# A change to a kernel

A Trainium2 kernel in Tile. Each change is traced through the code before it is run; then its result is given, and at the end why.

## The inputs

From the reference program:

~~~python
D_MODEL = 1024
BATCH = 1
SEQ = 256
DEPTH = 2
GRID_W = 64
CTX_LEN = 256
HEAD_DIM = 128
N_Q_HEADS = 8
N_KV_HEADS = 2
Q_PER_KV = N_Q_HEADS // N_KV_HEADS
ATTN_WIDTH = N_Q_HEADS * HEAD_DIM
KV_WIDTH = N_KV_HEADS * HEAD_DIM
WINDOW = 128
BLOCK = 128
BAND = BLOCK + 2 * WINDOW
N_FREQ = HEAD_DIM // 4
ROPE_BASE = 10000.0
D_RNN = D_MODEL
N_RNN_BLOCKS = 8
RNN_BLOCK_W = D_RNN // N_RNN_BLOCKS
CONV_W = 4
CONV_LEFT = 2
LRU_C = 8.0
N_BRANCH = 2
D_FF = ((8 * D_MODEL + 3 * 256 - 1) // (3 * 256)) * 256
IN_SIZES = (D_RNN, D_RNN, ATTN_WIDTH, KV_WIDTH, KV_WIDTH, N_BRANCH * D_MODEL)
IN_WIDTH = sum(IN_SIZES)
MOD_CHUNKS = 6
EPS = 1e-6
NEG_INF = -1e30
kernel_name = 'hybrid_rglru_swa_diffusion_block'
_drawn_inputs = setup_inputs
def setup_inputs(seed: int = 0) -> dict:
    key = jax.random.key(seed)
    ks = jax.random.split(key, 24)
    f32 = jnp.float32
    def nrm(k, shape, scale):
        return jax.random.normal(k, shape, f32) * scale
    L = DEPTH
    a0 = jax.random.uniform(ks[15], (L, 2, D_RNN), f32, 0.9, 0.999)
    return {
        'x': nrm(ks[0], (BATCH, SEQ, D_MODEL), 1.0),
        'c': nrm(ks[1], (BATCH, D_MODEL), 1.0),
        'ctx': nrm(ks[2], (BATCH, CTX_LEN, D_MODEL), 1.0),
        'c_ctx': nrm(ks[3], (D_MODEL,), 1.0),
        'w_mod': nrm(ks[4], (L, D_MODEL, MOD_CHUNKS * D_MODEL), 0.5 * D_MODEL ** -0.5),
        'b_mod': nrm(ks[5], (L, MOD_CHUNKS * D_MODEL), 0.02),
        'g_mix_pre': 1.0 + nrm(ks[6], (L, D_MODEL), 0.02),
        'g_mix_post': 1.0 + nrm(ks[7], (L, D_MODEL), 0.02),
        'g_ffn_pre': 1.0 + nrm(ks[8], (L, D_MODEL), 0.02),
        'g_ffn_post': 1.0 + nrm(ks[9], (L, D_MODEL), 0.02),
        'w_in': nrm(ks[10], (L, D_MODEL, IN_WIDTH), D_MODEL ** -0.5),
        'conv_w': nrm(ks[11], (L, CONV_W, D_RNN), CONV_W ** -0.5),
        'conv_b': nrm(ks[12], (L, D_RNN), 0.02),
        'lru_wa': nrm(ks[13], (L, 2, N_RNN_BLOCKS, RNN_BLOCK_W, RNN_BLOCK_W), RNN_BLOCK_W ** -0.5),
        'lru_ba': nrm(ks[14], (L, 2, D_RNN), 0.02),
        'lru_wx': nrm(ks[16], (L, 2, N_RNN_BLOCKS, RNN_BLOCK_W, RNN_BLOCK_W), RNN_BLOCK_W ** -0.5),
        'lru_bx': nrm(ks[17], (L, 2, D_RNN), 0.02),
        'lru_lam': jnp.log(a0) - jnp.log1p(-a0),
        'attn_sink': nrm(ks[18], (L, N_Q_HEADS), 0.5),
        'w_o_rnn': nrm(ks[19], (L, D_RNN, D_MODEL), D_RNN ** -0.5),
        'w_o_attn': nrm(ks[20], (L, ATTN_WIDTH, D_MODEL), ATTN_WIDTH ** -0.5),
        'w_out': nrm(ks[21], (L, D_MODEL, D_MODEL), D_MODEL ** -0.5),
        'w_ffn_in': nrm(ks[22], (L, D_MODEL, 2 * D_FF), D_MODEL ** -0.5),
        'w_ffn_out': nrm(ks[23], (L, D_FF, D_MODEL), D_FF ** -0.5),
    }
def setup_inputs(seed=0):
    import zlib
    import numpy as np
    out = dict(_drawn_inputs(seed))
    spreads = {}
    factors = {'g_mix_pre': 5.113,
     'g_mix_post': 6.603,
     'g_ffn_pre': 5.045,
     'g_ffn_post': 6.941,
     'lru_ba': 8.0,
     'lru_bx': 8.0,
     'attn_sink': 8.0}
    for name, (base, spread) in spreads.items():
        noise = np.random.default_rng([zlib.crc32(name.encode()), seed]).standard_normal(out[name].shape)
        drawn = base * np.exp(spread * noise) if base else spread * noise
        out[name] = jnp.asarray(drawn.astype(out[name].dtype))
    for name, factor in factors.items():
        out[name] = (out[name] * factor).astype(out[name].dtype)
    return out
~~~

## The kernel

This version passes the check below. Parts that the changes do not touch are left out, as marked.

~~~python
import math
from contextlib import ExitStack
import concourse.bass as bass
import concourse.tile as tile
from concourse import mybir
from concourse._compat import with_exitstack
F32 = mybir.dt.float32
F32R = mybir.dt.float32r
BF16 = mybir.dt.bfloat16
AF = mybir.ActivationFunctionType
ALU = mybir.AluOpType
AX = mybir.AxisListType
PSUM = bass.MemoryType.PSUM
P = 128
D = 1024
KD = 8
S = 256
T = 512
L = 2
NH = 8
NKV = 2
HD = 128
FF = 2816
NF = FF // P
GRID_W = 64
SCALE = HD ** -0.5
EPS = 1e-6
FF_PARTS = ((0, 6), (6, 14), (14, 22))
VEC = {}
# ... lines 30 to 41 left out
NVEC = _off
XR, GR, Q, K_, V_, GA, GB = 0, 8, 16, 24, 26, 28, 36
def layer_units(l):
    def col(sa, a, sb, b):
        return ("col", l, sa, a, sb, b)
# ... lines 47 to 78 left out
def unit_width(u):
    if u[0] == "lru":
        return 1024
    if u[0] == "row":
        return u[4] * 512
    return 2048
UNITS = layer_units(0) + layer_units(1)
MOD_CHUNKS = [(0, 2), (0, 3), (0, 4), (0, 5), (1, 0), (1, 1), (1, 2), (1, 3), (1, 4), (1, 5)]
class Unit:
    def __init__(self, his, los):
        self.his = his
        self.los = los
    def hi(self, off, n):
        s, o = divmod(off, 1024)
        return self.his[s][:, o:o + n]
    def lo(self, off, n):
        s, o = divmod(off, 1024)
        return self.los[s][:, o:o + n]
@with_exitstack
def tile_hybrid_block(ctx: ExitStack, tc: tile.TileContext, xin, wstream, mod_start, mod_stream,
                      vec, g_mix_post, g_ffn_post, b_mod, sink, consts, out):
    nc = tc.nc
    ctx.enter_context(tc.manual_schedule(engines={mybir.EngineType.PE, mybir.EngineType.SP}))
    V, A, G, PE = nc.vector, nc.scalar, nc.gpsimd, nc.tensor
    cst = ctx.enter_context(tc.tile_pool(name="cst", bufs=1))
    wl = ctx.enter_context(tc.tile_pool(name="wl", bufs=3))
    wh = ctx.enter_context(tc.tile_pool(name="wh", bufs=4))
    tp = ctx.enter_context(tc.tile_pool(name="tp", bufs=31))
    up = ctx.enter_context(tc.tile_pool(name="up", bufs=9))
    sm = ctx.enter_context(tc.tile_pool(name="sm", bufs=24))
    pm = ctx.enter_context(tc.tile_pool(name="pm", bufs=4, space=PSUM))
    pa = ctx.enter_context(tc.tile_pool(name="pa", bufs=4, space=PSUM))
    uid = [0]
    def nm(s):
        uid[0] += 1
        return f"{s}{uid[0]}"
    def tt(shape, dt=F32):
        return tp.tile(shape, dt, tag="T", name=nm("t"))
    def pair():
        return tt([P, 2, T], F32R)
    parts = {}
    def piece(key, per, shape, dt):
        t, i = parts.get(key, (None, per))
        if i == per:
            t, i = tt([P, per] + shape, dt), 0
        parts[key] = (t, i + 1)
        return t[:, i]
    def pairn(n, key):
        return pair() if n == T else piece(key, 2, [2, n], F32R)
    def gate_tile(n, key):
        return piece((key, n), 2 * T // n, [n], F32)
    def ut(shape, dt=F32):
        return up.tile(shape, dt, tag="U", name=nm("u"))
    def col(n=1, dt=F32):
        return sm.tile([P, n], dt, tag=f"c{n}", name=nm("c"))
    def mmb():
        return pm.tile([P, T], F32, tag="mm", name=nm("pm"))
    def auxb(shape=(P, T)):
        return pa.tile(list(shape), F32, tag="aux", name=nm("pa"))
    KO = (0, 2, 1, 3, 4, 6, 5, 7)
    def hi_copy(eng, dst, src):
        if eng == "A":
            A.copy(dst, src)
        else:
            V.tensor_copy(dst, src)
    def lo_sub(eng, dst, src, hi):
        (G if eng == "G" else V).tensor_tensor(out=dst, in0=src, in1=hi.bitcast(F32), op=ALU.subtract)
    def split_psum(ps_ap, hi_ap, lo_ap):
        A.copy(hi_ap, ps_ap)
        lo_sub("V", lo_ap, ps_ap, hi_ap)
    def split_sb(src, hi_ap, lo_ap, hi="V", lo="V"):
        hi_copy(hi, hi_ap, src)
        lo_sub(lo, lo_ap, src, hi_ap)
    def mm(o, w, x, start, stop):
        PE.matmul(o, lhsT=w, rhs=x, start=bool(start), stop=bool(stop))
    def mm3(o, ah, al, bh, bl, first, last):
        mm(o, ah, bh, first, False)
        mm(o, ah, bl, False, False)
        mm(o, al, bh, False, last)
# ... lines 158 to 160 left out
    hi_pat = ["A"]
    hi_n = [0]
    def dma_next():
        u = next(dma_units, None)
        if u is None:
            return
        w = unit_width(u)
        raw = wl.tile([P, 2048], F32, tag="wl", name=nm("wl"))
        nc.sync.dma_start(out=raw[:, :w],
                          in_=wstream[woff[0]:woff[0] + P * w].rearrange("(p w) -> p w", p=P))
        woff[0] += P * w
        raws.append((raw, w))
    part_units = []
    def split_half(big=False):
        if not part_units or part_units[-1][3]:
            if not raws:
                return
            raw, w = raws.pop(0)
            part_units.append([raw, w, Unit([], []), False, 0])
        p = part_units[-1]
        raw, w, u, _, s0 = p
        n = min(1024, w - s0)
        if big:
            hi, lo = tt([P, 1024], F32R), tt([P, 1024], F32R)
        else:
            hi = wh.tile([P, 1024], F32R, tag="wh", name=nm("wh"))
            lo = wh.tile([P, 1024], F32R, tag="wlo", name=nm("wlo"))
        hi_copy(hi_pat[0][hi_n[0] % len(hi_pat[0])], hi[:, :n], raw[:, s0:s0 + n])
        lo_sub("V", lo[:, :n], raw[:, s0:s0 + n], hi[:, :n])
        hi_n[0] += 1
        u.his.append(hi)
        u.los.append(lo)
        p[4] = s0 + n
        p[3] = p[4] >= w
    def split_next():
        split_half()
        if part_units and not part_units[-1][3]:
            split_half()
    def unit(presplit=True):
        if not part_units:
            split_half()
        if not part_units[0][3]:
            split_half()
        u = part_units.pop(0)[2]
        dma_next()
        if presplit and not part_units:
            split_next()
        return u
    def proj_into(ps, u, off, src, n0, n1):
        for k in range(KD):
            mm3(ps[:, n0:n1], u.hi(off + k * P, P), u.lo(off + k * P, P),
                src[k][:, 0, n0:n1], src[k][:, 1, n0:n1], k == 0, k == KD - 1)
    def proj_many(targets, src, n0, n1, k0=0, k1=KD):
        for k in range(k0, k1):
            for ps, u, off in targets:
                mm3(ps[:, n0:n1], u.hi(off + k * P, P), u.lo(off + k * P, P),
                    src[k][:, 0, n0:n1], src[k][:, 1, n0:n1], k == 0, k == KD - 1)
    def proj(u, off, src, n0, n1, bank=mmb):
        ps = bank()
        proj_into(ps, u, off, src, n0, n1)
        return ps
    vt = cst.tile([P, NVEC], F32, name="vt")
    nc.sync.dma_start(out=vt, in_=vec)
    ct = cst.tile([P, 1024], F32, name="ct")
    A.dma_start(out=ct, in_=consts)
    sk = cst.tile([P, 2, L * NH], F32, name="sk")
    A.dma_start(out=sk[:, 0, :], in_=sink.partition_broadcast(P))
# ... lines 228 to 231 left out
    negh = cst.tile([P, 1], F32, name="negh")
    G.memset(negh, -0.5)
    def vcol(key, i=0, n=1):
        return vt[:, VEC[key] + i:VEC[key] + i + n]
    def mean_sq(src):
        ss = col()
        junk = ut([P, D], BF16)
        A.activation(out=junk[:, :src.shape[-1]], in_=src, func=AF.Square, scale=D ** -0.5, accum_out=ss)
        return ss
    def rstd_of(s0, s1=None):
        ms = col()
        if s1 is None:
            V.tensor_scalar(out=ms, in0=s0, scalar1=EPS, scalar2=None, op0=ALU.add)
        else:
            V.scalar_tensor_tensor(out=ms, in0=s0, scalar=EPS, in1=s1, op0=ALU.add, op1=ALU.add)
        r = col()
        G.tensor_tensor(out=r, in0=ms, in1=negh, op=ALU.pow)
        return r
    def h_block(h, ft, c0, c1, ps, ab, lo):
        a, b = ab[:, 0, ft:ft + 1], ab[:, 1, ft:ft + 1]
        hi = h[ft][:, 0, c0:c1]
        A.activation(out=hi, in_=ps, func=AF.Identity, scale=a, bias=b)
        h32 = ut([P, S])[:, :c1 - c0]
        V.tensor_scalar(out=h32, in0=ps, scalar1=a, scalar2=b, op0=ALU.mult, op1=ALU.add)
        lo_sub(lo, h[ft][:, 1, c0:c1], h32, hi)
    def x_transposed(xn, ft, ps):
        for i, x in enumerate(xn):
            PE.transpose(ps[:, i * P:(i + 1) * P], x[:, ft * P:(ft + 1) * P], ident)
    sc_ = cst.tile([P, 16], F32, name="silu_c")
    A.activation(out=sc_, in_=vt[:, 0:16], func=AF.Silu)
    cmod = (sc_[:, 0:8], sc_[:, 8:16])
    chi = cst.tile([P, 16], F32R, name="chi")
    V.tensor_copy(chi, sc_)
    clo = cst.tile([P, 16], F32R, name="clo")
    lo_sub("V", clo, sc_, chi)
    st = tt([P, KD, 4, 32], F32R)
    for i, src in enumerate((chi[:, 0:8], chi[:, 8:16], clo[:, 0:8], clo[:, 8:16])):
        V.tensor_copy(st[:, :, i, :], src.unsqueeze(2).to_broadcast([P, KD, 32]))
    ab_t = {}
    def ab_of(key):
        if key not in ab_t:
            ab_t[key] = cst.tile([P, 2, 2, 8], F32, name=f"ab{key[0]}{key[1]}")
        return ab_t[key]
    mod_raw = []
    def start_dma(ft):
        raw = wl.tile([P, 2048], F32, tag="wl", name=nm("wl"))
        nc.sync.dma_start(out=raw, in_=mod_start[ft * P * 2048:(ft + 1) * P * 2048].rearrange("(p w) -> p w", p=P))
        mod_raw.append(raw)
    mod_hl = {}
    def start_split(ft):
        raw = mod_raw.pop(0)
        his, los = [], []
        for i in range(2):
            hi, lo = tt([P, 1024], F32R), tt([P, 1024], F32R)
            hi_copy("A", hi, raw[:, i * 1024:(i + 1) * 1024])
            lo_sub("V" if i == 0 or ft % 2 else "G", lo, raw[:, i * 1024:(i + 1) * 1024], hi)
            his.append(hi)
            los.append(lo)
        mod_hl[ft] = Unit(his, los)
    def start_mod(ft):
        u = mod_hl.pop(ft)
        ps = auxb((P, 2 * P))
        for k in range(KD):
            w = st[:, k].rearrange("p a b -> p (a b)")
            mm(ps, w, u.hi(k * 256, 256), k == 0, False)
            mm(ps, w, u.lo(k * 256, 256), False, k == KD - 1)
        row = ut([P, 2 * P])
        A.copy(row, ps)
        return row
    bsc = cst.tile([P, 8], F32, name="bsc")
    V.tensor_scalar(out=bsc, in0=vcol(("bmod", 0), 8, 8), scalar1=1.0, scalar2=None, op0=ALU.add)
    def start_ab(ft, row):
        ab = ab_of((0, 0))
        ps = auxb((P, 2, 4, 32))
        for ch in range(2):
            PE.transpose(ps[:, ch].rearrange("p a b -> p (a b)"), row[:, ch * P:(ch + 1) * P], ident)
        d = sm.tile([P, 2, 2], F32, tag="d22", name=nm("c"), bufs=3)
        e = sm.tile([P, 2, 2], F32, tag="e22", name=nm("c"), bufs=3)
        V.tensor_copy(e, ps[:, :, 2:4, 0])
        V.tensor_tensor(out=d, in0=ps[:, :, 0:2, 0], in1=e, op=ALU.add)
        V.tensor_scalar(out=ab[:, :, 1, ft], in0=d[:, 0, :], scalar1=vcol(("bmod", 0), ft), scalar2=None, op0=ALU.add)
        V.tensor_scalar(out=ab[:, :, 0, ft], in0=d[:, 1, :], scalar1=bsc[:, ft:ft + 1],
                        scalar2=vcol(("gmp", 0), ft), op0=ALU.add, op1=ALU.mult)
    def kv_step(uk, uv, psk, psv, src, k, halves):
        first, last = k == KO[0], k == KO[-1]
        for n0, n1 in halves:
            if uk:
                for g in range(NKV):
                    mm3(psk[g][:, n0:n1], uk.hi(g * 1024 + k * P, P), uk.lo(g * 1024 + k * P, P),
                        src[k][:, 0, n0:n1], src[k][:, 1, n0:n1], first, last)
            if uv:
                for t in range(n0 // P, n1 // P):
                    tok = slice(t * P, (t + 1) * P)
                    mm3(psv[t // 2][:, t % 2, :], src[k][:, 0, tok], src[k][:, 1, tok],
                        uv.hi(k * 256, 256), uv.lo(k * 256, 256), first and t % 2 == 0, last and t % 2 == 1)
# ... lines 327 to 338 left out
        V.tensor_scalar(out=x_t[t], in0=x_t[t], scalar1=r, scalar2=None, op0=ALU.mult)
    psk = [mmb() for _ in range(NKV)]
    psv = [pm.tile([P, 2, 2 * HD], F32, tag="mm", name=nm("pm")) for _ in range(2)]
    for i in range(KD + 3):
# ... lines 343 to 350 left out
        if i < 2:
            split_next()
        if 1 <= i <= KD:
            ft = i - 1
# ... lines 355 to 365 left out
    dma_next()
    split_next()
    V.tensor_scalar(out=sk[:, 1, :], in0=sk[:, 0, :], scalar1=-1.0, scalar2=None, op0=ALU.mult)
    bfc = cst.tile([P, 3, P], BF16, name="bfc")
# ... lines 370 to 372 left out
    ones_r = cst.tile([P, P], F32R, name="ones_r")
    V.tensor_copy(ones_r, ones)
    lam = vt[:, VEC["lam", 0]:VEC["lam", 0] + 32]
    lt = [cst.tile([P, 32], F32, name=f"lam{i}") for i in range(5)]
    e, z, z2, q_, nsp = lt
    nal = q_
    def softplus_table():
        V.tensor_scalar(out=nal, in0=lam, scalar1=-1.0, scalar2=None, op0=ALU.mult)
        V.tensor_tensor(out=nal, in0=nal, in1=lam, op=ALU.min)
        A.activation(out=e, in_=nal, func=AF.Exp)
        A.activation(out=z, in_=e, func=AF.Ln)
        V.tensor_tensor(out=z, in0=nal, in1=z, op=ALU.subtract)
        V.scalar_tensor_tensor(out=e, in0=z, scalar=1.0, in1=e, op0=ALU.add, op1=ALU.mult)
        V.tensor_scalar(out=z2, in0=e, scalar1=2.0, scalar2=None, op0=ALU.add)
        V.reciprocal(out=z2, in_=z2)
        V.tensor_tensor(out=z, in0=e, in1=z2, op=ALU.mult)
        V.tensor_tensor(out=z2, in0=z, in1=z, op=ALU.mult)
        V.tensor_scalar(out=q_, in0=z2, scalar1=1.0 / 17, scalar2=1.0 / 15, op0=ALU.mult, op1=ALU.add)
        for d in (13, 11, 9, 7, 5, 3, 1):
            V.tensor_tensor(out=q_, in0=q_, in1=z2, op=ALU.mult)
            V.tensor_scalar(out=q_, in0=q_, scalar1=1.0 / d, scalar2=None, op0=ALU.add)
        V.tensor_tensor(out=q_, in0=q_, in1=z, op=ALU.mult)
        V.tensor_scalar(out=z, in0=lam, scalar1=-1.0, scalar2=0.0, op0=ALU.mult, op1=ALU.max)
        V.scalar_tensor_tensor(out=z, in0=q_, scalar=2.0, in1=z, op0=ALU.mult, op1=ALU.add)
        V.tensor_scalar(out=nsp, in0=z, scalar1=-8.0, scalar2=None, op0=ALU.mult)
        V.tensor_scalar(out=e, in0=z, scalar1=4.0, scalar2=None, op0=ALU.mult)
# ... lines 399 to 404 left out
    def mod_dma():
        if mod_i[0] < len(pieces):
            i = mod_i[0]
            mod_i[0] += 1
            raw = tt([P, D])
            nc.sync.dma_start(out=raw, in_=mod_stream[i * P * D:(i + 1) * P * D].rearrange("(p w) -> p w", p=P))
            mod_q.append(raw)
    def mod_gen():
        mod_dma()
        yield
        for l, ch in MOD_CHUNKS:
            nv = 2 if (l == 0 or ch < 2) else 1
            accs = [tt([P, D]) for _ in range(nv)]
            for k in range(KD):
                if (l, ch, k) != (0, 2, 0) and not mod_q:
                    mod_dma()
                raw = mod_q.pop(0)
                mod_dma()
                for s in range(nv):
                    if k == 0:
                        V.tensor_scalar(out=accs[s], in0=raw, scalar1=cmod[s][:, 0:1], scalar2=None, op0=ALU.mult)
                    else:
                        V.scalar_tensor_tensor(out=accs[s], in0=raw, scalar=cmod[s][:, k:k + 1], in1=accs[s],
                                               op0=ALU.mult, op1=ALU.add)
                if k == KD - 1 and ch in (2, 5):
                    gs = []
                    brow = tt([P, D])
                    nc.sync.dma_start(out=brow[0:1, :], in_=b_mod[l:l + 1, ch * D:(ch + 1) * D])
                    for s in range(nv):
                        G.tensor_tensor(out=accs[s][0:1, :], in0=accs[s][0:1, :], in1=brow[0:1, :], op=ALU.add)
                    for s in range(nv):
                        g = tt([P, D])
                        nc.sync.dma_start(out=g, in_=g_post[ch][l].partition_broadcast(P))
                        gs.append(g)
                if k < KD - 1:
                    yield
            pending.append((l, ch, accs, gs if ch in (2, 5) else None))
            yield
    pending = []
    held = []
    HELD = ((1, 3), (1, 4), (1, 5))
    def reduce_mod(l, ch, accs, gs, bank=auxb):
        pss = []
        for s, acc in enumerate(accs):
            if ch in (2, 5):
                for hf in range(2):
                    pss.append(bank())
                    PE.matmul(pss[-1], lhsT=ones, rhs=acc[:, hf * T:(hf + 1) * T], start=True, stop=True)
            else:
                pss.append(bank())
                for ft in range(KD):
                    PE.matmul(pss[-1][:, 2 * ft:2 * ft + 2], lhsT=acc[:, ft * P:(ft + 1) * P], rhs=ones[:, 0:2],
                              start=True, stop=True)
        def finish():
            if ch in (2, 5):
                for i, ps in enumerate(pss):
                    g = gs[i // 2][:, (i % 2) * T:(i % 2 + 1) * T]
                    V.tensor_tensor(out=g, in0=g, in1=ps, op=ALU.mult)
                for s, g in enumerate(gs):
                    gg[l, ch, s] = g
                return
            which, is_sc = divmod(ch, 3)
            ab = ab_of((l, which))
            for s, ps in enumerate(pss):
                dst = ab[:, s, 1 - is_sc, :]
                V.tensor_tensor(out=dst, in0=ps[:, 0:16].rearrange("p (f two) -> p f two", two=2)[:, :, 0],
                                in1=vcol(("bmod", l), ch * 8, 8), op=ALU.add)
                if is_sc:
                    V.scalar_tensor_tensor(out=dst, in0=dst, scalar=1.0,
                                           in1=vcol(("gfp" if which else "gmp", l), 0, 8),
                                           op0=ALU.add, op1=ALU.mult)
        return finish
    mods = mod_gen()
    def tick(n=1):
        while pending:
            p = pending.pop(0)
            if p[:2] in HELD:
                held.append(p)
            else:
                reduce_mod(*p)()
        for _ in range(n):
            if pending:
                break
            next(mods, None)
    for l in range(L):
        need = l < L - 1
        N = T if need else S
        NT = N // P
        HALVES = ((0, S), (S, T))[:N // S]
        def rope(ps, dst, ctx_too):
            qf = ut([P, S])
            qs = ut([P, S])
            V.tensor_tensor(out=qf, in0=ps[:, :S], in1=ropeC, op=ALU.mult)
            for blk in range(4):
                A.copy(qs[blk * 32:blk * 32 + 32, :], ps[(blk ^ 1) * 32:(blk ^ 1) * 32 + 32, :S])
            G.tensor_tensor(out=qs, in0=qs, in1=ropeS, op=ALU.mult)
            if ctx_too:
                split_psum(ps[:, S:T], dst[:, 0, S:T], dst[:, 1, S:T])
            V.tensor_tensor(out=qf, in0=qf, in1=qs, op=ALU.add)
            split_sb(qf, dst[:, 0, :S], dst[:, 1, :S])
# ... lines 505 to 507 left out
        for g in range(NKV):
            rope(psk[g], kT[g], True)
        for t2 in range(2):
            split_psum(psv[t2], vhi[:, 2 * t2:2 * t2 + 2, :], vlo[:, 2 * t2:2 * t2 + 2, :])
        def scores(hd, q):
            k = kT[hd // 4]
            snk = l * NH + hd
            jobs = [(0, 0), (1, 0)] + ([(2, S), (3, S)] if need else [])
            nj = len(jobs)
            pss = []
            mx, ngm, rs, se, rc = (col(4) for _ in range(5))
            for qt, k0 in jobs:
# ... lines 520 to 522 left out
                qc = slice(qt * P, (qt + 1) * P)
                mm(o, q[:, 0, qc], k[:, 0, k0:T], True, False)
                if qt < 2:
                    mo = (1 - qt) * P
                    mm(ps[:, mo:mo + P], bfc[:, 0, :], bfc[:, 1 + qt, :], False, False)
                mm(o, q[:, 0, qc], k[:, 1, k0:T], False, False)
                mm(o, q[:, 1, qc], k[:, 0, k0:T], False, True)
                pss.append(o)
                if qt < 2:
                    V.reduce_max(out=mx[:, qt:qt + 1], in_=o, axis=AX.X)
                elif qt == 3:
                    V.reduce_max(out=mx[:, 2:4], in_=ps.rearrange("p (a b) -> p a b", a=2), axis=AX.X)
            V.tensor_scalar(out=ngm[:, :nj], in0=mx[:, :nj], scalar1=-SCALE, scalar2=sk[:, 1, snk:snk + 1],
                            op0=ALU.mult, op1=ALU.min)
            probs = []
            for qt, k0 in jobs:
                if qt < 3:
                    pt = ut([P, T])
                pr = pt[:, :T] if qt < 2 else pt[:, (qt - 2) * S:(qt - 1) * S]
                A.activation(out=pr, in_=pss[qt], func=AF.Exp, scale=SCALE, bias=ngm[:, qt:qt + 1],
                             accum_out=rs[:, qt:qt + 1])
                probs.append(pr)
            A.activation(out=se[:, :nj], in_=ngm[:, :nj], func=AF.Exp, bias=sk[:, 0, snk:snk + 1])
            def normalise():
                V.tensor_tensor(out=rs[:, :nj], in0=rs[:, :nj], in1=se[:, :nj], op=ALU.add)
                V.reciprocal(out=rc[:, :nj], in_=rs[:, :nj])
                for qt, _ in jobs:
                    V.tensor_scalar(out=probs[qt], in0=probs[qt], scalar1=rc[:, qt:qt + 1], scalar2=None,
                                    op0=ALU.mult)
            return probs, normalise
        def probs_transposed(probs):
            ph = []
            for q0, kt0 in [(0, 0), (0, 2)] + ([(2, 0)] if need else []):
                ps = pm.tile([P, 2, S], F32, tag="mm", name=nm("pm"))
                for k2 in range(2):
                    for q2 in range(2):
                        PE.transpose(ps[:, k2, q2 * P:(q2 + 1) * P],
                                     probs[q0 + q2][:, (kt0 + k2) * P:(kt0 + k2 + 1) * P], ident)
                d = pair()
                split_psum(ps.rearrange("p a b -> p (a b)"), d[:, 0, :], d[:, 1, :])
                ph.append(d)
            return ph
        def weighted_values(hd, ph):
            g = hd // 4
            po = auxb()
            jobs = [(0, [(ph[kt // 2], kt % 2, kt) for kt in range(4)])]
            if need:
                jobs.append((S, [(ph[2], kt, 2 + kt) for kt in range(2)]))
            for o0, ks in jobs:
                for i, (d, k2, kt) in enumerate(ks):
                    vs = slice(g * HD, (g + 1) * HD)
                    mm3(po[:, o0:o0 + S], vhi[:, kt, vs], vlo[:, kt, vs],
                        d[:, 0, k2 * S:(k2 + 1) * S], d[:, 1, k2 * S:(k2 + 1) * S], i == 0, i == len(ks) - 1)
            o = pairn(N, "o")
            split_psum(po[:, :N], o[:, 0, :N], o[:, 1, :N])
            return o
        oT = []
        ga = []
        qp, prb = {}, {}
        pts = {}
        for i in range(NH + 3):
            if i < NH:
                if i % 2 == 0:
                    u = unit(need or i > 0)
                psq = proj(u, (i % 2) * 1024, h, 0, N)
                qp[i] = pairn(N, "q")
                rope(psq, qp[i], need)
            if 1 <= i <= NH:
                prb[i - 1], norm_fn = scores(i - 1, qp.pop(i - 1))
            if i < NH and not need:
                if i % 2 == 0:
                    ug = unit()
                p1 = proj(ug, (i % 2) * 1024, h, 0, N)
                gate = gate_tile(N, "ga")
                A.activation(out=gate, in_=p1[:, :N], func=AF.Tanh, scale=0.5)
                ga.append(gate)
            if i >= 3:
                oT.append(weighted_values(i - 3, pts.pop(i - 3)))
            if 1 <= i <= NH:
                norm_fn()
            if 2 <= i <= NH + 1:
                pts[i - 2] = probs_transposed(prb.pop(i - 2))
        tb = []
        def gated_attn(j):
            u = unit()
            p1 = proj(u, 0, h, 0, N)
            th = ut([P, T])[:, :N]
            A.activation(out=th, in_=p1[:, :N], func=AF.Tanh, scale=0.5)
            p2 = proj(u, 1024, oT, 0, N)
            tb.append(gate_tile(N, "tb"))
            V.scalar_tensor_tensor(out=tb[j], in0=th, scalar=1.0, in1=p2[:, :N], op0=ALU.add, op1=ALU.mult)
        if need:
            tick()
            softplus_table()
            for j in range(KD):
                gated_attn(j)
                tick(2)
        yg = [None] * KD
        def conv(n, ps):
            xa = ut([P, 2, S])
            pv = ps.rearrange("p (s t) -> p s t", s=2)
            cw = [vcol(("cw", l), k * 8 + n) for k in range(4)]
            xf = xa.rearrange("p s t -> p (s t)")
            A.activation(out=xf, in_=ps, func=AF.Identity, scale=cw[2], bias=vcol(("cb", l), n))
            for kk, sh in ((0, -2), (1, -1), (3, 1)):
                o = xa[:, :, max(0, -sh):S - max(0, sh)]
                V.scalar_tensor_tensor(out=o, in0=pv[:, :, max(0, sh):S + min(0, sh)], scalar=cw[kk], in1=o,
                                       op0=ALU.mult, op1=ALU.add)
            xp = pair()
            split_sb(xf, xp[:, 0, :], xp[:, 1, :])
            return xf, xp
        def gates(n, i, u, xp):
            ri = []
            for dr in range(2):
                rt = tt([P, 2, T])
                for m, bk in ((0, "ba"), (1, "bx")):
                    ps = auxb()
                    wo = (i * 4 + dr * 2 + m) * P
                    mm3(ps, u.hi(wo, P), u.lo(wo, P), xp[:, 0, :], xp[:, 1, :], True, True)
                    A.activation(out=rt[:, m, :], in_=ps, func=AF.Sigmoid, bias=vcol((bk, l), dr * 8 + n))
                ri.append(rt)
            return ri
        def decays(n, ri, xf):
            ust = tt([P, 2, T])
            for dr in range(2):
                rt = ri[dr]
                li = l * 16 + dr * 8 + n
                A.activation(out=ust[:, dr, :], in_=rt[:, 0, :], func=AF.Tanh, scale=hsp[:, li:li + 1])
                A.activation(out=rt[:, 0, :], in_=rt[:, 0, :], func=AF.Exp, scale=nsp[:, li:li + 1])
                G.tensor_tensor(out=rt[:, 1, :], in0=rt[:, 1, :], in1=xf, op=ALU.mult)
            return ust
        def recur(n, ri, ust, gel):
            for dr in range(2):
                b, a, hs = ust[:, dr, :], ri[dr][:, 0, :], ri[dr][:, 1, :]
                V.scalar_tensor_tensor(out=b, in0=a, scalar=1.0, in1=b, op0=ALU.add, op1=ALU.mult)
                V.tensor_tensor(out=b, in0=b, in1=hs, op=ALU.mult)
                if dr == 0:
                    V.tensor_tensor_scan(out=hs[:, S:T], data0=a[:, S:T], data1=b[:, S:T], initial=0.0,
                                         op0=ALU.mult, op1=ALU.add)
                    V.tensor_tensor_scan(out=hs[:, 0:S], data0=a[:, 0:S], data1=b[:, 0:S],
                                         initial=hs[:, T - 1:T], op0=ALU.mult, op1=ALU.add)
                else:
                    V.tensor_tensor_scan(out=hs[:, ::-1], data0=a[:, ::-1], data1=b[:, ::-1], initial=0.0,
                                         op0=ALU.mult, op1=ALU.add)
            y = ri[0][:, 1, :N]
            V.tensor_tensor(out=y, in0=y, in1=ri[1][:, 1, :N], op=ALU.add)
            V.tensor_tensor(out=y, in0=y, in1=gel, op=ALU.mult)
            d = pairn(N, "yg")
            split_sb(y, d[:, 0, :N], d[:, 1, :N], lo="G")
            yg[n] = d
        hi_pat[0] = "AV"
        def finish_group(prev, stage):
            if not prev:
                return
            if stage == 0:
                for c in prev:
                    c["u"] = decays(c["n"], c["r"], c["x"])
            elif stage == 1:
                for c in prev:
                    A.activation(out=c["u"], in_=c["u"], func=AF.Sqrt)
            else:
                c = prev[stage - 2]
                recur(c["n"], c["r"], c["u"], c["g"])
        prev = None
        for n0 in range(0, KD, 2):
            u = unit(False)
            px = [proj(u, i * 1024, h, 0, T) for i in range(2)]
            finish_group(prev, 0)
            xa = [conv(n0, px[0])]
            split_next()
            finish_group(prev, 1)
            u = unit(False)
            pg = [proj(u, i * 1024, h, 0, N) for i in range(2)]
            xa.append(conv(n0 + 1, px[1]))
            split_half()
            finish_group(prev, 2)
            if not need:
                gated_attn(n0 // 2)
                split_half()
            finish_group(prev, 3)
            u = unit(False)
            cur = []
            for i, (xf, xp) in enumerate(xa):
                cur.append({"n": n0 + i, "x": xf, "r": gates(n0 + i, i, u, xp)})
            split_next()
            for i in range(2):
                g = ut([P, T])[:, :N]
                A.activation(out=g, in_=pg[i][:, :N], func=AF.Gelu_apprx_tanh)
                cur[i]["g"] = g
            prev = cur
        hi_pat[0] = "A"
        finish_group(prev, 0)
        finish_group(prev, 1)
        if need:
            for j in range(KD):
                if j % 2 == 0:
                    u = unit()
                p1 = proj(u, (j % 2) * 1024, h, 0, N)
                gate = gate_tile(N, "ga")
                A.activation(out=gate, in_=p1[:, :N], func=AF.Tanh, scale=0.5)
                ga.append(gate)
                if j in (0, 1):
                    finish_group(prev, 2 + j)
                else:
                    tick(1)
        else:
            for j in range(4, KD):
                gated_attn(j)
                if j in (4, 5):
                    finish_group(prev, j - 2)
        mg = []
        for j in range(KD):
            if j % 2 == 0:
                u = unit()
            p2 = proj(u, (j % 2) * 1024, yg, 0, N)
            z_ = ut([P, T])[:, :N]
            V.scalar_tensor_tensor(out=z_, in0=ga[j], scalar=1.0, in1=p2[:, :N], op0=ALU.add, op1=ALU.mult)
            V.tensor_tensor(out=z_, in0=z_, in1=tb[j], op=ALU.add)
            d = pairn(N, "mg")
            A.activation(out=d[:, 0, :N], in_=z_, func=AF.Copy, scale=0.5)
            V.scalar_tensor_tensor(out=d[:, 1, :N], in0=z_, scalar=0.5, in1=d[:, 0, :N].bitcast(F32),
                                   op0=ALU.mult, op1=ALU.subtract)
            mg.append(d)
            if need:
                tick(1)
        if need:
            x_t = []
            for t in range(4):
                xt = tt([P, D])
                nc.sync.dma_start(out=xt, in_=xin[t * P:(t + 1) * P, :])
                x_t.append(xt)
        def row_mm(ps, u, kk, srcs, t, first, last):
            tok = slice(t * P, (t + 1) * P)
            for i, k in enumerate(kk):
                mm3(ps, srcs[k][:, 0, tok], srcs[k][:, 1, tok], u.hi(i * 512, 512), u.lo(i * 512, 512),
                    first and i == 0, last and i == len(kk) - 1)
        ybank = {}
        def row_acc(srcs, ks, first):
            for ch in range(2):
                for i in range(0, len(ks), 4):
                    u = unit()
                    for t in range(NT):
                        if first and i == 0:
                            ybank[t, ch] = mmb()
                        row_mm(ybank[t, ch], u, ks[i:i + 4], srcs, t, first and i == 0, False)
        def row_out(srcs, ks, m_t, first):
            groups = [ks[i:i + 4] for i in range(0, len(ks), 4)]
            ng = len(groups)
            for ch in range(2):
                pss = [mmb() for _ in range(NT)]
                for gi in range(ng):
                    u = unit()
                    for t in range(NT):
                        row_mm(pss[t], u, groups[gi], srcs, t, gi == 0, gi == ng - 1)
# ... lines 777 to 782 left out
        class Chain:
            def __init__(self, t, which, m, first):
                self.t, self.m, self.first = t, m, first
                self.g = gg[l, which, t // 2]
            def half0(self, ps):
                m0 = self.m[:, :T]
                src = ps
                if not (self.first or ybank):
                    V.tensor_tensor(out=m0, in0=ps, in1=m0, op=ALU.add)
                    src = m0
                self.s0 = mean_sq(src)
                V.tensor_tensor(out=m0, in0=src, in1=self.g[:, :T], op=ALU.mult)
            def half1(self, ps):
                src = ps
                if not (self.first or ybank):
                    src = self.m[:, T:]
                    V.tensor_tensor(out=src, in0=ps, in1=src, op=ALU.add)
                s1 = mean_sq(src)
                self.m1 = ut([P, T])
                V.tensor_tensor(out=self.m1, in0=src, in1=self.g[:, T:], op=ALU.mult)
                self.r = rstd_of(s1, self.s0)
            def add(self, then=None):
                x = x_t[self.t]
                q = []
                for cs, m in ((slice(0, T), self.m[:, :T]), (slice(T, D), self.m1)):
                    V.scalar_tensor_tensor(out=x[:, cs], in0=m, scalar=self.r, in1=x[:, cs],
                                           op0=ALU.mult, op1=ALU.add)
                    if then:
                        then(self.t, cs, x)
                    else:
                        q.append(mean_sq(x[:, cs]))
                self.q = q
            def rstd(self):
                self.r = rstd_of(*self.q)
            def norm(self, eng="V"):
                for cs in (slice(0, T), slice(T, D)):
                    o, i = self.m[:, cs], x_t[self.t][:, cs]
                    if eng == "A":
                        A.activation(out=o, in_=i, func=AF.Copy, scale=self.r)
                    else:
                        V.tensor_scalar(out=o, in0=i, scalar1=self.r, scalar2=None, op0=ALU.mult)
        def transposed(xn):
            w = len(xn) * P
            per = T // w
            out_ = []
            for f0 in range(0, KD, per):
                ps = auxb((P, per, w))
                for f in range(per):
                    x_transposed(xn, f0 + f, ps[:, f, :])
                    out_.append(ps[:, f, :])
            return out_
        def row_out_both(srcs, ks, m_t, which, first, hn, ab, make_steps):
# ... lines 835 to 837 left out
            for gi in range(2):
                u = unit()
                for t in range(4):
                    row_mm(pss[t], u, groups[gi], srcs, t, gi == 0, gi == 1)
            us = [unit(), unit(False)]
            with tc.manual_schedule():
                for t in range(4):
                    ch_[t].half0(pss[t])
                pss = [mmb() for _ in range(4)]
                def rows(t, gi):
                    row_mm(pss[t], us[gi], groups[gi], srcs, t, gi == 0, gi == 1)
# ... lines 849 to 862 left out
                rows(3, 0)
                split_half()
                c.norm()
                split_half()
                rows(2, 1)
                tr = transposed(m_t[0:2])
                rows(3, 1)
                c, d = ch_[2], ch_[3]
                lo = "VGVGVGVG"
                for i, ft in enumerate(KO):
                    h_block(hn, ft, 0, S, tr[ft], ab[:, 0], lo[i])
                    if i == 0:
                        uA = unit(False)
                    if i in (3, 5):
                        split_half()
                uB = unit(False)
                c.half1(pss[2])
                d.half1(pss[3])
# ... lines 881 to 889 left out
                for k in KO:
                    if k == KO[6]:
                        tr = transposed(m_t[2:4])
                    stepB(k, 0, S)
                for i, ft in enumerate(KO):
                    h_block(hn, ft, S, T, tr[ft], ab[:, 1], lo[i])
                for k in KO:
                    stepA(k, S, T)
                split_half()
                split_half()
                for k in KO:
                    stepB(k, S, T)
        def row_out_lat(srcs, ks, m_t, which, first, hn, ab):
# ... lines 903 to 905 left out
            def more(big):
                while len(part_units) < 1 or not part_units[0][3]:
                    split_half(big)
                us.append(unit(False))
            def bank(t, ch):
                return ybank[t, ch] if ybank else mmb()
            def rows(ps, t, ch, gi):
                row_mm(ps, us[2 * ch + gi], groups[gi], srcs, t, gi == 0 and not ybank, gi == 1)
            def store(t, cs, x):
                nc.sync.dma_start(out=out[t * P:(t + 1) * P, cs], in_=x[:, cs])
            with tc.manual_schedule():
                more(False)
                more(False)
                c, d = ch_
                ps = bank(0, 0)
                rows(ps, 0, 0, 0)
                rows(ps, 0, 0, 1)
                more(True)
                more(True)
                c.half0(ps)
                ps = bank(0, 1)
# ... lines 927 to 936 left out
                d.half0(ps)
                if not hn:
                    ps = bank(1, 1)
                    rows(ps, 1, 1, 0)
                    rows(ps, 1, 1, 1)
                    d.half1(ps)
                    d.add(store)
                    return None
                split_half()
                split_half()
                uA = unit(False)
                ps = bank(1, 1)
                rows(ps, 1, 1, 0)
                tr = [auxb((P, 2, S)) for _ in range(4)]
                def turn(t):
                    for ft in range(KD):
                        PE.transpose(tr[ft // 2][:, ft % 2, t * P:(t + 1) * P], m_t[t][:, ft * P:(ft + 1) * P], ident)
                turn(0)
                split_half()
                split_half()
                uB = unit(False)
                rows(ps, 1, 1, 1)
                fin = [reduce_mod(*p, bank=mmb) for p in held]
                d.half1(ps)
                d.add()
                d.rstd()
                for f in fin[:2]:
                    f()
                d.norm()
                turn(1)
                for i, ft in enumerate(KO):
                    h_block(hn, ft, 0, S, tr[ft // 2][:, ft % 2, :], ab[:, 0], "VG"[i % 2])
                fin[2]()
                pf = [pm.tile([P, 2, S], F32, tag="mm", name=nm("pm")) for _ in range(2)]
                for p, u in zip(pf, (uA, uB)):
                    for k in KO:
                        for i in range(2):
                            mm3(p[:, i, :], u.hi(i * 1024 + k * P, P), u.lo(i * 1024 + k * P, P),
                                hn[k][:, 0, :], hn[k][:, 1, :], not i and k == KO[0], i and k == KO[-1])
                split_half()
                split_half()
                return pf
        def ff_gate(p1, p2):
            sg = ut([P, T])[:, :N]
            A.activation(out=sg, in_=p1[:, :N], func=AF.Silu)
            V.tensor_tensor(out=sg, in0=p2[:, :N], in1=sg, op=ALU.mult)
            d = pairn(N, "f")
            split_sb(sg, d[:, 0, :N], d[:, 1, :N], lo="G")
            return d
        m_t = [tt([P, D]) for _ in range(NT)]
        h2 = [pairn(N, "h2") for _ in range(KD)]
        fs = {}
        ks = list(range(KD))
        ab = ab_of((l, 1))
        if need:
            psf = []
            def ff_steps(uA, uB):
                psf.extend(mmb() for _ in range(4))
                def step(u, p):
                    def f(k, n0, n1):
                        for i in range(2):
                            mm3(p[i][:, n0:n1], u.hi(i * 1024 + k * P, P), u.lo(i * 1024 + k * P, P),
                                h2[k][:, 0, n0:n1], h2[k][:, 1, n0:n1], k == KO[0], k == KO[-1])
                    return f
                return step(uA, psf[0:2]), step(uB, psf[2:4])
            row_out_both(mg, ks, m_t, 2, True, h2, ab, ff_steps)
            fs[0] = ff_gate(psf[0], psf[1])
            fs[1] = ff_gate(psf[2], psf[3])
        else:
            pf = row_out_lat(mg, ks, m_t, 2, True, h2, ab)
            for i in range(2):
                fs[i] = ff_gate(pf[i][:, 0, :], pf[i][:, 1, :])
        for pi, (f0, f1) in enumerate(FF_PARTS):
            for f in range(f0, f1):
                if f in fs:
                    continue
                u = unit()
                p1 = proj(u, 0, h2, 0, N, mmb if need else auxb)
                p2 = proj(u, 1024, h2, 0, N, mmb if need else auxb)
                fs[f] = ff_gate(p1, p2)
                tick(3 if need else 1)
            if pi == 0:
                y_t = [tt([P, D]) for _ in range(NT)]
            ks = list(range(f0, f1))
            if pi < len(FF_PARTS) - 1:
                if need:
                    row_out(fs, ks, y_t, pi == 0)
                else:
                    row_acc(fs, ks, pi == 0)
            fs = fs if pi == len(FF_PARTS) - 1 else {}
        if need:
            h = [pair() for _ in range(KD)]
            psk, psv = [], []
            def kv_steps(uk, uv):
                psk.extend(mmb() for _ in range(NKV))
                psv.extend(pm.tile([P, 2, 2 * HD], F32, tag="mm", name=nm("pm")) for _ in range(2))
                def sk_(k, n0, n1):
                    kv_step(uk, None, psk, psv, h, k, ((n0, n1),))
                def sv_(k, n0, n1):
                    kv_step(None, uv, psk, psv, h, k, ((n0, n1),))
                return sk_, sv_
            row_out_both(fs, ks, y_t, 5, False, h, ab_of((l + 1, 0)), kv_steps)
        else:
            row_out_lat(fs, ks, y_t, 5, False, None, None)
def _consts():
    import numpy as np
# ... lines 1043 to 1057 left out
def _layout(inputs):
    import numpy as np
    w = {k: np.asarray(v) for k, v in inputs.items()}
    def colt(l, src, ct):
        return w[src][l][:, ct * P:(ct + 1) * P].reshape(KD, P, P).transpose(1, 0, 2)
    parts = []
    for u in UNITS:
        l = u[1]
        if u[0] == "col":
            a = np.stack([colt(l, u[2], u[3]), colt(l, u[4], u[5])], axis=1)
        elif u[0] == "v":
            a = w["w_in"][l][:, V_ * P:(V_ + 2) * P].reshape(KD, P, 256).transpose(1, 0, 2)
        elif u[0] == "lru":
            n = u[2]
            a = np.stack([np.stack([w[k][l, d, n + i] for d in range(2) for k in ("lru_wa", "lru_wx")])
# ... lines 1073 to 1078 left out
    def mod(l, ch, k):
        return np.ascontiguousarray(w["w_mod"][l][k * P:(k + 1) * P, ch * D:(ch + 1) * D]).reshape(-1)
# ... lines 1081 to 1084 left out
    def put(key, a):
        a = np.asarray(a).reshape(-1, P).T
        vec[:, VEC[key]:VEC[key] + a.shape[1]] = a
# ... lines 1088 to 1110 left out
def kernel(**inputs):
    import numpy as np
    import concourse.bacc as bacc
    from concourse.bass_utils import run_bass_kernel_spmd
    nc = bacc.Bacc("TRN2", target_bir_lowering=False, num_devices=1)
    arrays, args = {}, {}
    for name, a in _layout(inputs).items():
        a = np.ascontiguousarray(a)
        arrays[f"in_{name}"] = a
        args[name] = nc.dram_tensor(f"in_{name}", a.shape, mybir.dt.from_np(a.dtype), kind="ExternalInput").ap()
    args["out"] = nc.dram_tensor("out_0", (S, D), F32, kind="ExternalOutput").ap()
    with tile.TileContext(nc) as tc:
        tile_hybrid_block(tc, **args)
    r = run_bass_kernel_spmd(nc, [arrays], core_ids=[0])
    return np.asarray(r.results[0]["out_0"]).reshape(1, S, D)
~~~

## The check

Each version is built for the chip and then run in the instruction-level simulator with its race detector on. The run must end, and the outputs must be finite and agree with the reference within bounds. A version can fail by a data race, a semaphore race, a deadlock, NaN or inf, wrong values, a read of memory that it has not written, or a refusal by the build. The simulator fills memory that was never written with NaN and refuses most reads of bytes that still belong to an earlier tile. Tile gives a tile its slot at its first write; tiles of one tag take their slots in the order in which the code first writes them, while other ready work may be reordered; a deadlock over slots is found when the kernel is built. The race detector takes semaphore waits and drains, with what follows from them, as order. Queue order serves between TensorE's matmuls and transposes, except in the row-tile case below; on another engine it does not order a compute instruction's write after an earlier compute instruction's read, whatever the distance. It also counts as data races, when nothing orders them, two engines on one PSUM bank and 32-partition quadrant, reads included; two matmuls from different row tiles of one tiling mode into one bank and quadrant; and two Pool instructions in which different Q7 cores both read or both write the same 16 partitions, the cores being counted from each operand's start partition. A wait on an engine's compute instruction covers its earlier compute instructions. Most reads of SBUF or PSUM bytes last written under another tensor's name are refused, padding included.

## Change 1, to the kernel above

~~~diff
--- before.py
+++ after.py
@@ -603,14 +603,21 @@
             if 2 <= i <= NH + 1:
                 pts[i - 2] = probs_transposed(prb.pop(i - 2))
         tb = []
+        def gated_mm(j, presplit):
+            u = unit(presplit)
+            p1 = proj(u, 0, h, 0, N)
+            p2 = proj(u, 1024, oT, 0, N)
+            th = ut([P, T])[:, :N]
+            def gate():
+                A.activation(out=th, in_=p1[:, :N], func=AF.Tanh, scale=0.5)
+            def finish():
+                tb.append(gate_tile(N, "tb"))
+                V.scalar_tensor_tensor(out=tb[j], in0=th, scalar=1.0, in1=p2[:, :N], op0=ALU.add, op1=ALU.mult)
+            return gate, finish
         def gated_attn(j):
-            u = unit()
-            p1 = proj(u, 0, h, 0, N)
-            th = ut([P, T])[:, :N]
-            A.activation(out=th, in_=p1[:, :N], func=AF.Tanh, scale=0.5)
-            p2 = proj(u, 1024, oT, 0, N)
-            tb.append(gate_tile(N, "tb"))
-            V.scalar_tensor_tensor(out=tb[j], in0=th, scalar=1.0, in1=p2[:, :N], op0=ALU.add, op1=ALU.mult)
+            gate, finish = gated_mm(j, True)
+            gate()
+            finish()
         if need:
             tick()
             softplus_table()
@@ -670,49 +677,78 @@
             d = pairn(N, "yg")
             split_sb(y, d[:, 0, :N], d[:, 1, :N], lo="G")
             yg[n] = d
-        hi_pat[0] = "AV"
-        def finish_group(prev, stage):
-            if not prev:
-                return
-            if stage == 0:
-                for c in prev:
-                    c["u"] = decays(c["n"], c["r"], c["x"])
-            elif stage == 1:
-                for c in prev:
-                    A.activation(out=c["u"], in_=c["u"], func=AF.Sqrt)
-            else:
-                c = prev[stage - 2]
+        def sqrts(prev):
+            for c in prev:
+                A.activation(out=c["u"], in_=c["u"], func=AF.Sqrt)
+        def decay(prev, i):
+            if prev:
+                c = prev[i]
+                c["u"] = decays(c["n"], c["r"], c["x"])
+        def finish_channel(prev, i):
+            if prev:
+                c = prev[i]
                 recur(c["n"], c["r"], c["u"], c["g"])
         prev = None
-        for n0 in range(0, KD, 2):
-            u = unit(False)
-            px = [proj(u, i * 1024, h, 0, T) for i in range(2)]
-            finish_group(prev, 0)
-            xa = [conv(n0, px[0])]
-            split_next()
-            finish_group(prev, 1)
-            u = unit(False)
-            pg = [proj(u, i * 1024, h, 0, N) for i in range(2)]
-            xa.append(conv(n0 + 1, px[1]))
-            split_half()
-            finish_group(prev, 2)
-            if not need:
-                gated_attn(n0 // 2)
-                split_half()
-            finish_group(prev, 3)
-            u = unit(False)
-            cur = []
-            for i, (xf, xp) in enumerate(xa):
-                cur.append({"n": n0 + i, "x": xf, "r": gates(n0 + i, i, u, xp)})
-            split_next()
-            for i in range(2):
-                g = ut([P, T])[:, :N]
-                A.activation(out=g, in_=pg[i][:, :N], func=AF.Gelu_apprx_tanh)
-                cur[i]["g"] = g
-            prev = cur
-        hi_pat[0] = "A"
-        finish_group(prev, 0)
-        finish_group(prev, 1)
+        with tc.manual_schedule():
+            hi_pat[0] = "AAV"
+            for n0 in range(0, KD, 2):
+                u = unit(False)
+                px = [proj(u, 0, h, 0, T)]
+                split_half()
+                split_half()
+                decay(prev, 0)
+                xa = [conv(n0, px[0])]
+                px.append(proj(u, 1024, h, 0, T))
+                split_half()
+                decay(prev, 1)
+                if prev:
+                    sqrts(prev)
+                finish_channel(prev, 0)
+                u = unit(False)
+                pg = [proj(u, i * 1024, h, 0, N) for i in range(2)]
+                xa.append(conv(n0 + 1, px[1]))
+                if not need:
+                    split_half()
+                gel = []
+                for i in range(2):
+                    gel.append(ut([P, T])[:, :N])
+                    A.activation(out=gel[i], in_=pg[i][:, :N], func=AF.Gelu_apprx_tanh)
+                if not need:
+                    gate, fin = gated_mm(n0 // 2, False)
+                    split_half()
+                finish_channel(prev, 1)
+                split_half()
+                if not need:
+                    gate()
+                split_half()
+                if not need:
+                    fin()
+                u = unit(False)
+                cur = []
+                for i, (xf, xp) in enumerate(xa):
+                    cur.append({"n": n0 + i, "x": xf, "r": gates(n0 + i, i, u, xp), "g": gel[i]})
+                prev = cur
+            hi_pat[0] = "A"
+            decay(prev, 0)
+            decay(prev, 1)
+            if need:
+                sqrts(prev)
+            else:
+                gate, fin = gated_mm(4, False)
+                split_half()
+                split_half()
+                sqrts(prev)
+                gate()
+                fin()
+                split_half()
+                finish_channel(prev, 0)
+                split_half()
+                gate, fin = gated_mm(5, False)
+                gate()
+                fin()
+                finish_channel(prev, 1)
+                split_half()
+                split_half()
         if need:
             for j in range(KD):
                 if j % 2 == 0:
@@ -722,14 +758,12 @@
                 A.activation(out=gate, in_=p1[:, :N], func=AF.Tanh, scale=0.5)
                 ga.append(gate)
                 if j in (0, 1):
-                    finish_group(prev, 2 + j)
+                    finish_channel(prev, j)
                 else:
                     tick(1)
         else:
-            for j in range(4, KD):
+            for j in (6, 7):
                 gated_attn(j)
-                if j in (4, 5):
-                    finish_group(prev, j - 2)
         mg = []
         for j in range(KD):
             if j % 2 == 0:
~~~

### Trace

1. The diff in order.
   - `gated_mm` splits `gated_attn` into matmuls (two "mm" banks), `gate` (a "U" tile) and `finish` (a "tb" piece of tag "T").
   - `finish_group` becomes `sqrts`, `decay` and `finish_channel`.
   - The channel loop moves under `with tc.manual_schedule():`, with new places for `split_half`, decays, Gelu and recurrences. `hi_pat` becomes "AAV".
   - After the loop, layer 1 runs the gated steps 4 and 5 inside the manual block, around `sqrts` and `finish_channel`.
   - The last loops call `finish_channel(prev, j)`, or `gated_attn` for 6 and 7 only.

2. Do the "wh"/"wlo" slots (4 each) hold in strict order?
   - Layer 1, numbering halves: xr #1, #2; gr #3, #4 after px0; gated #5 needs #1, which px0 has read. #6 needs #2, read by px1. lru #7 needs #3, and #8 needs #4, both read by pg. #9 needs #5, read by p1. The next trip's #10 needs #6, read by p2, and #11 needs #7, read by `gates`.
   - After the last trip: #10 and #11 (unit 5) need #6 and #7. #12 and #13 need unit 4's halves, already multiplied. #14 and #15 need unit 5's, multiplied in `gated_mm(5, False)`.
   - Layer 0: the fifth half (lru) needs xr's first, the sixth xr's second and the seventh gr's first. Each has been read.
   - The unit order (xr, gr, gated, lru) is the old one. The first `dma_next` calls are left out, but `unit` splits anything still missing before it pops.

3. PSUM "mm" has 4 banks. px0 is released by `conv`, px1 by the second `conv`, and pg0/pg1 by the Gelu. p1 and p2 of `gated_mm` come after both. `gate()` and `fin()` precede the next trip's px. At most three are live. "aux" banks in `gates` are each followed by their Sigmoid. Both fit.

4. The "U" tag has 9 slots. At the worst point of a layer 1 trip five are live in code order: the old gel1, xa0', xa1', gel0' and gel1', with `th` later in place of the old gel1. Each recurrence reads `c["g"]` before its slot is needed again.

5. Values: `decay` writes `c["u"]` with Tanh. `sqrts` runs on both channels after both decays, and `recur` comes later. `xf` is read by `decay` in the next trip, still under its own tile. Within `gated_mm`, `tb[j]` is appended in `finish`, in the order j = 0 to 7. The Tanh, Sqrt and recurrence data are as before. No new operand crosses an engine limit, since Pool still touches only SBUF.

6. Is tag "T", 31 slots of 4 KiB, enough when every engine keeps code order? First, what the modulation work holds in layer 1.
   - Layer 0 gives one `next` from `tick()`, 16 from the gated steps, 6 from the ga loop and 8 from mg, then 20 calls of `tick(3)`. A chunk takes 8 steps. The first `tick(3)` ends (0, 5), and the six layer 1 chunks take three calls each, so all ten are done after 19 calls and the twentieth parks (1, 5).
   - Held: accs of (1,3), (1,4), (1,5), one each since nv is 1; gs of (1,5); gg of (1,2). That is 5 tiles.
   - Cross-check at the end of layer 0: fs 8, y_t 4, new h 8, x_t 4, gg (0,5) 2, and these 5 make 31. This equals `bufs=31`, so the 5 is consistent with the passing code.

7. The layer 1 base in the trip n0 = 6: h 8 (full pairs), oT 4 (`pairn(256)` packs two), ga 2 (four pieces each), tb 1 (j = 0..2), yg 2 (0..3), x_t 2 (tokens of t = 0 and 1), modulation 5. The sum is 24.
   - `decay(prev, 0)`, `conv` and `decay(prev, 1)` give rt 4, xp 1, ust 2: 31. It just fits.
   - `finish_channel(prev, 0)`: the second rt and ust0 are finished before the yg4 tile is written, so the new tile fits. After it, base 25, rt 2, ust 1, xp 1 make 29. xp1 makes 30.
   - `finish_channel(prev, 1)` leaves 25 + 2 = 27. yg5 and tb[3] go into tiles already counted. `gates` of channel 6 gives 29, then xp0 is free. Channel 7 gives 30, then xp1 is free: 29.
   - Smaller n0 trips hold fewer yg tiles, hence fewer in all.

8. Would the old loop not have needed 32 at its second `conv` (24 + rt 4 + ust 2 + xp 2)? Before this change Vector, Scalar and Pool were not in strict order. The body of `recur` writes only into rt and ust, and its first new "T" tile is `d = pairn(N, "yg")` at the end. It could run ahead of xp1's first write and free ust0 and one rt. The count does not contradict the passing code.

9. After the layer 1 loop: base 25 (yg is now 3 tiles), rt 4 for channels 6 and 7, so 29. `decay(prev, 0)` and `decay(prev, 1)` write two ust tiles: 31, all full. `gated_mm(4, False)` takes no new "T" tile: it uses PSUM and then `th` in "U". `sqrts(prev)` works in place.
   - Then `fin()` runs `tb.append(gate_tile(N, "tb"))` with j = 4. The pieces number `2 * T // n` = 4, and j = 0..3 used the first tile, so this is a new "T" tile, the 32nd.
   - Can any of the 31 be released first? h and oT are read by gated steps 5, 6 and 7. ga, tb and yg are read in the mg loop. x_t, gg and the held accs are read in `row_out_lat`. rt and ust of both channels are read by `recur`, in `finish_channel(prev, 0)` and `finish_channel(prev, 1)`, both written after this `fin()`.

10. Could the recurrence go ahead, as in the old code? `fin()` is a Vector instruction and so are the `recur` instructions that free its ust and second rt; only the low-half subtract at the end of `recur` is on Pool. Under `tc.manual_schedule()`, which names no engine subset, Vector keeps code order. The `scalar_tensor_tensor` into tb[4] waits for a slot that only later Vector work frees. It is a closed wait.

11. Layer 0 for comparison: h 8, tb 4, yg 6, rt 4, ust 2 make 24 at the loop's end. The modulation tiles fit beside these, and no gated step stands between decays and recurrences. At this point only layer 1 meets the limit.

12. Weighing: the weight slots, PSUM, "U" and values hold. The slot cycle of steps 9 and 10 follows from the printed order on any schedule and is met at build time, before any run. The margin is one slot, and the cross-check to 31 supports the count. The forecast is a deadlock over tag "T" at tb[4] in layer 1.

Verdict before the run: it deadlocks (chance of passing: 9 in 100).

### Result

The version deadlocked.

~~~text
DeadlockException: Deadlock detected!
Tile wl1699_9819 (needed by I-9820, InstDMACopy from kernel.py::169) is waiting for a slot of tag 'wl' of pool 'wl' (bufs=3); all of that tag's slots are held by wl1662_9598, wl1677_9658, wl1691_9744.
Tile t1685_9722 (needed by I-9723, InstTensorScalarPtr from kernel.py::615) is waiting for a slot of tag 'T' of pool 'tp' (bufs=31); all of that tag's slots are held by t1016_5747, t1028_5821, t1092_6292, t1128_6515, t1155_6673, t1165_6741, t1166_6742, t1167_6743, t1168_6744, t1169_6745, t1170_6746, t1171_6747, t1172_6748, t1314_7544, t1370_7859, t1399_7987, t1419_8122, t1467_8384, t1487_8478, t1523_8720, t1550_8865, t1596_9157, t1642_9449, t1663_9600, t1666_9611, t1669_9622, t1672_9633, t1675_9644, t1676_9651, t717_4021, t718_4023.
Tile wh1704_9876 (needed by I-9878, InstTensorCopy from kernel.py::141) is waiting for a slot of tag 'wh' of pool 'wh' (bufs=4); all of that tag's slots are held by wh1686_9724, wh1689_9740, wh1695_9810, wh1697_9814.
If the tiles on a line above must be live at the same time, raise bufs= for their tag or give some of them another tag.
  line 1156, in kernel: with tile.TileContext(nc) as tc:
~~~

## Trying a fix

Steps 9 and 10 found it: t1685 is tb[4], its 31 listed holders are step 9's 31, and later Vector work must free one. The wl1699 and wh1704 lines follow, as low halves queue behind. Writing `fin()` after `finish_channel(prev, 0)` frees slots first.

~~~diff
--- before.py
+++ after.py
@@ -740,7 +740,7 @@
                 sqrts(prev)
                 gate()
+                split_half()
+                finish_channel(prev, 0)
                 fin()
-                split_half()
-                finish_channel(prev, 0)
                 split_half()
                 gate, fin = gated_mm(5, False)
~~~

Channel 6's recurrence frees its `ust` and second `rt` before the new yg tile is written: 31 - 2 + 1 = 30, so tb[4] makes 31, and yg[6] then frees the first `rt`. tb[5] and yg[7] use existing tiles. Gated step 4's p2 bank stays held slightly longer, but `fin()` still precedes `gated_mm(5, False)`. "U" holds at most two gels and `th`. The remaining risk is a fault in the unreached tail, which keeps the old order. Chance of passing: 88 in 100.

The patched version passed the check.

The run confirms that the cycle over tag "T" is gone and that the unreached tail passes the same check; the patched version was not run on a chip. The patch cures the fault: channel 6's recurrence, which frees slots, now precedes the write that needs one. It gives up finishing gated step 4 before that recurrence, so p2 keeps its bank longer. The rest of the change stays.

## Why change 1 failed

The deciding rule comes from the stated check: a tile takes its slot at its first write, and tiles of one tag are first written in code order. Under an order fixed for every engine, a write must not wait for a slot that only later work of its own engine frees. Before the change the outer schedule fixed only PE and SP, so Vector could run the recurrence ahead, up to its own new tile.

On a chip. The build stops while the instructions are being ordered, so no program exists and nothing reaches a chip.

The trace in hindsight. The forecast was right, and steps 9 and 10 decided it. Step 10 took as given that `tc.manual_schedule()` without an engine list fixes Vector too; the deadlock, and the pass of the patched version after only a reordering of Vector's lines, support it. Step 12's words "on any schedule" are false: the cycle needs Vector's code order, since the old code also wrote tb[4] before channel 6's recurrence and passed with Vector free to reorder. Step 8's account of how the old loop fitted was not tested in isolation. The message also shows that the slot order got through the channel loop in layer 1, including its last trip, n0 = 6, which step 7 put at exactly 31.

To carry over. When a block is moved under a fixed order for all engines, recount each tag at every first write in code order, including pieces that open a new shared tile. A tile whose slot is freed only by later work on the same engine, or by other work that waits for the tile's first write, deadlocks, even where free reordering had let it pass.
